# A change to a kernel

A Trainium2 kernel in Tile. Each change is traced through the code before it is run; then its result is given, and at the end why.

## The inputs

From the reference program:

~~~python
D_MODEL = 2048
BATCH = 1
SEQ = 256
DEPTH = 1
D_MIX = D_MODEL
GMLP_WIDTH = D_MIX // 2
GMLP_GROUP = 128
GMLP_HEADS = GMLP_WIDTH // GMLP_GROUP
CHUNK = 128
V_HEAD = 128
MLA_WIDTH = D_MIX - GMLP_WIDTH
MLA_HEADS = MLA_WIDTH // V_HEAD
QK_NOPE = 128
QK_ROPE = 64
Q_RANK = D_MODEL // 4
KV_RANK = D_MODEL // 8
IN_COLS = 2 * GMLP_WIDTH + Q_RANK + KV_RANK + QK_ROPE
D_FF = ((8 * D_MODEL // 3 + 255) // 256) * 256
Q_BLOCK = 128
ROPE_THETA = 10000.0
EPS = 1e-6
N_MOD = 9
kernel_name = "hybrid_gmlp_mla_macaron_adaln_encoder"
_first_inputs = setup_inputs
_narrow_inputs = setup_inputs
~~~

The reference program's inputs, by name, type and shape:

~~~text
x: float32 [1, 256, 2048]
c: float32 [1, 2048]
positions: int32 [1, 256]
w_ada: float32 [1, 2048, 18432]
b_ada: float32 [1, 18432]
ffn1_norm: float32 [1, 2048]
ffn1_w_gate: float32 [1, 2048, 5632]
ffn1_w_up: float32 [1, 2048, 5632]
ffn1_w_down: float32 [1, 5632, 2048]
mix_norm: float32 [1, 2048]
w_in: float32 [1, 2048, 2880]
gmlp_v_norm: float32 [1, 1024]
gmlp_w_s: float32 [1, 8, 128, 128]
gmlp_b_s: float32 [1, 8, 128]
q_lat_norm: float32 [1, 512]
w_uq: float32 [1, 512, 1536]
kv_lat_norm: float32 [1, 256]
w_ukv: float32 [1, 256, 2048]
q_nope_norm: float32 [1, 128]
q_rope_norm: float32 [1, 64]
k_nope_norm: float32 [1, 128]
k_rope_norm: float32 [1, 64]
out_norm_gmlp: float32 [1, 1024]
out_norm_mla: float32 [1, 1024]
w_out: float32 [1, 2048, 2048]
ffn2_norm: float32 [1, 2048]
ffn2_w_gate: float32 [1, 2048, 5632]
ffn2_w_up: float32 [1, 2048, 5632]
ffn2_w_down: float32 [1, 5632, 2048]
final_norm: float32 [1, 2048]
~~~

## The kernel

This version passes the check below. Parts that the changes do not touch are left out, as marked.

~~~python
import math
from contextlib import ExitStack
import concourse.bass as bass
import concourse.tile as tile
from concourse import mybir
from concourse._compat import with_exitstack
F32 = mybir.dt.float32
F32R = mybir.dt.float32r
I32 = mybir.dt.int32
AF = mybir.ActivationFunctionType
ALU = mybir.AluOpType
AX = mybir.AxisListType
PSUM = bass.MemoryType.PSUM
P = 128
D = 2048
T = 256
KT = D // P
FF = 5632
NPG = 22
HALF_PG = 11
FK = 22
GROUPS = (3, 3, 3, 3, 4)
HEADS = 8
EPS = 1e-6
SCALE = (128 + 64) ** -0.5
SH1, SC1, G1, SH2, SC2, G2, SH3, SC3, G3 = range(9)
COLS = {}
_at = 0
for _name, _n in (
    ("b_ada", 144), ("ffn1_norm", 16), ("mix_norm", 16), ("ffn2_norm", 16), ("final_norm", 16),
    ("q_lat_norm", 4), ("kv_lat_norm", 2), ("q_nope_norm", 1), ("k_nope_norm", 1),
    ("out_norm_gmlp", 8), ("out_norm_mla", 8), ("b_s", 8), ("q_rope_norm", 64), ("k_rope_norm", 64),
    ("inv_freq", 64), ("ident", 128), ("c", 16),
):
    COLS[_name] = (_at, _n)
    _at += _n
NCST = _at
def _parts(value, bits, n):
    out = []
    for _ in range(n - 1):
        e = math.floor(math.log2(value))
        q = 2.0 ** (e - bits + 1)
        part = math.floor(value / q) * q
        out.append(part)
        value -= part
    out.append(value)
    return out
TWO_PI_PARTS = _parts(2.0 * math.pi, 11, 4)
@with_exitstack
def encoder_layer(ctx: ExitStack, tc: tile.TileContext, xT, pos, cst, vnorm, w_ada, gu1k, gu1, dn1,
# ... lines 51 to 53 left out
    const = ctx.enter_context(tc.tile_pool(name="const", bufs=1))
    rawp = ctx.enter_context(tc.tile_pool(name="rawp", bufs=5))
    splitp = ctx.enter_context(tc.tile_pool(name="splitp", bufs=3))
    nslot = ctx.enter_context(tc.tile_pool(name="nslot", bufs=1))
    tmp = ctx.enter_context(tc.tile_pool(name="tmp", bufs=2))
    psum = ctx.enter_context(tc.tile_pool(name="psum", bufs=4, space=PSUM))
    h = const.tile([P, KT, T], F32, name="h")
    cs = const.tile([P, NCST], F32, name="cs")
    cb = const.tile([P, D], F32, name="cb")
    mods = const.tile([P, 9, KT], F32, name="mods")
    stats = const.tile([P, 192], F32, name="stats")
    ones_d = const.tile([P, 1], F32, name="ones_d")
    ones_w = const.tile([P, 1], F32, name="ones_w")
    half_m = const.tile([P, 16], F32, name="half_m")
    cosn = const.tile([P, 2, 32], F32, name="cosn")
    sinn = const.tile([P, 2, 32], F32, name="sinn")
    def col(name, a=0, b=None):
        s, n = COLS[name]
        return cs[:, s + a : s + (n if b is None else b)]
    ident = col("ident")
    b_ada = col("b_ada").rearrange("p (m d) -> p m d", m=9)
    sync.dma_start(cs, cst)
    for q in range(4):
        sync.dma_start(h[:, 4 * q : 4 * q + 4], xT[:, 4 * q : 4 * q + 4])
    pool.memset(ones_d, 1.0 / D)
    pool.memset(ones_w, 2.0 / D)
    pool.memset(half_m, -0.5)
    mark = {"stat": 0, "dve": None}
    def stat(n):
        at = mark["stat"]
        mark["stat"] = at + n
        return stats[:, at : at + n]
    def bank(tag, name):
        return psum.tile([P, 512], F32, tag=tag, name=name)
    def mm(out, w, x, start, stop):
        pe.matmul(out, w, x, start=start, stop=stop, skip_group_check=True)
    def mod_col(m, d, pieces=1, pinned=False):
        w = rawp.tile([P, D], F32, tag="raw", name=f"ada{m}_{d}")
        sync.dma_start(w, w_ada[m, d])
        def product():
            acc = mods[:, m, d : d + 1]
            for i in range(pieces):
                sl = slice(i * D // pieces, (i + 1) * D // pieces)
                dve.tensor_tensor_reduce(out=w[:, sl], in0=w[:, sl], in1=cb[:, sl], scale=0.5,
                                         scalar=acc if i else 0.0, op0=ALU.mult, op1=ALU.add, accum_out=acc)
        if pinned:
            with tc.issue_after(mark["dve"].ins):
                product()
        else:
            product()
    def mod_end(m, d0, d1, kind, gain=None):
        v = mods[:, m, d0:d1]
        dve.tensor_tensor(v, v, b_ada[:, m, d0:d1], op=ALU.add)
        if kind == "scale":
            dve.scalar_tensor_tensor(v, v, 1.0, col(gain, d0, d1), op0=ALU.add, op1=ALU.mult)
        elif kind == "gate":
            dve.tensor_scalar(v, v, 0.25, None, op0=ALU.mult)
    plan = []
    for m, kind, gain in ((SC2, "scale", "mix_norm"), (SH2, "shift", None), (G2, "plain", None),
                          (SC3, "scale", "ffn2_norm"), (SH3, "shift", None), (G3, "gate", None)):
        plan += [(m, d, kind, gain) for d in range(KT)]
    def ada(n, pieces=1):
        for _ in range(min(n, len(plan))):
            m, d, kind, gain = plan.pop(0)
            mod_col(m, d, pieces, True)
            if d == KT - 1:
                mod_end(m, 0, KT, kind, gain)
    def split(src, n=D, cut=D // 2):
        raw = rawp.tile([P, D], F32, tag="raw", name="raw")
        sync.dma_start(raw[:, :n], src)
        out = []
        for a, b in ((0, cut), (cut, n)):
            hi = splitp.tile([P, D // 2], F32R, tag="hi", name="whi")[:, : b - a]
            lo = splitp.tile([P, D // 2], F32R, tag="lo", name="wlo")[:, : b - a]
            act.copy(hi, raw[:, a:b])
            mark["dve"] = dve.tensor_tensor(lo, raw[:, a:b], hi.bitcast(F32), op=ALU.subtract)
            out.append((hi, lo))
        return out
    def rstd(ss, n):
        r = stat(n)
        dve.tensor_scalar(ss, ss, EPS, None, op0=ALU.add)
        pool.tensor_tensor(r, ss, half_m[:, :n], op=ALU.pow)
        return r
    class RowNorm:
        def __init__(self, tiles):
            self.acc = tmp.tile([P, T], F32, tag="acc", name="acc")
            self.last = tiles - 1
        def add(self, d, src):
            if d == 0:
                act.activation(self.acc, src, AF.Square)
                return
            sq = tmp.tile([P, T], F32, tag="sq", name="sq")
            act.activation(sq, src, AF.Square)
            if d == self.last:
                self.sq = sq
            else:
                dve.tensor_tensor(self.acc, self.acc, sq, op=ALU.add)
        def done(self, weight):
            ps = bank("aux", "ps_ss")
            for t in range(2):
                tok = slice(t * P, t * P + P)
                mm(ps[:, t : t + 1], self.acc[:, tok], weight, True, False)
                mm(ps[:, t : t + 1], self.sq[:, tok], weight, False, True)
            return spread(ps)
    def spread(ps):
        ss = stat(2)
        dve.tensor_scalar(ss, ps[:, 0:2], EPS, None, op0=ALU.add)
        r = stat(2)
        pool.tensor_tensor(r, ss, half_m[:, :2], op=ALU.pow)
        rb = bank("aux", "ps_rb")
        for t in range(2):
            mm(rb[:, t * P : t * P + P], r[:, t : t + 1].to_broadcast([P, P]), ident, True, True)
        return rb[:, :T]
    def new_n():
        return (nslot.tile([P, KT, T], F32R, tag="nh", name="nh"), nslot.tile([P, KT, T], F32R, tag="nl", name="nl"))
    def make_n(n, rb, d, sh, gs):
        nr = tmp.tile([P, T], F32, tag="nr", name="nr")
        s = mods[:, sh, d : d + 1]
        hi, lo = n[0][:, d], n[1][:, d]
        dve.scalar_tensor_tensor(nr, h[:, d], mods[:, gs, d : d + 1], rb, op0=ALU.mult, op1=ALU.mult)
        act.activation(hi, nr, AF.Identity, bias=s)
        dve.scalar_tensor_tensor(lo, nr, s, hi.bitcast(F32), op0=ALU.add, op1=ALU.subtract)
    def acc_of(banks, f):
        return banks[f // 2][:, (f % 2) * T : (f % 2) * T + T]
    def gu_chunk(w, banks, n, kt0, nk, first, last):
        kts = [range(kt0, kt0 + (nk + 1) // 2), range(kt0 + (nk + 1) // 2, kt0 + nk)]
        for (whi, wlo), ks in zip(w, kts):
            hi, lo = (x.rearrange("p (k f c) -> p k f c", k=len(ks), f=4) for x in (whi, wlo))
            for k, kt in enumerate(ks):
                for f in range(4):
                    o = acc_of(banks, f)
                    mm(o, hi[:, k, f], n[0][:, kt], first and kt == kt0 and f % 2 == 0, False)
                    mm(o, hi[:, k, f], n[1][:, kt], False, False)
            for k, kt in enumerate(ks):
                for f in range(4):
                    mm(acc_of(banks, f), lo[:, k, f], n[0][:, kt], False, last and kt == kt0 + nk - 1)
    def swiglu(ftmp, src, slot):
        g, u = src[:, :T], src[:, T:]
        th = ftmp.tile([P, T], F32, tag="th", name="th")
        s = ftmp.tile([P, T], F32, tag="sg", name="sg")
        a = ftmp.tile([P, T], F32, tag="a", name="a")
        act.activation(th, g, AF.Tanh, scale=0.5)
        dve.scalar_tensor_tensor(s, th, 1.0, g, op0=ALU.add, op1=ALU.mult)
        dve.tensor_tensor(a, s, u, op=ALU.mult)
        act.copy(slot[:, 0], a)
        dve.tensor_tensor(slot[:, 1], a, slot[:, 0].bitcast(F32), op=ALU.subtract)
    def ffn(gu, dn, n, gate, ada_pg, ada_dn, lead, groups, prep, norm, before_down=None):
        with tc.tile_pool(name="actp", bufs=1) as actp, tc.tile_pool(name="ftmp", bufs=2) as ftmp:
            def tag(pg):
                return "acc" if pg % 2 == 0 else "aux"
            def finish(pg, banks, slots):
                for j in range(2):
                    f = pg * 2 + j
                    slot = actp.tile([P, 2, T], F32R, tag=f"a{f % FK}", name=f"s{f}")
                    swiglu(ftmp, banks[j], slot)
                    slots.append(slot)
            def grouped(slots):
                part = {}
                def keep_part(pg, banks):
                    for j in range(2):
                        f = pg * 2 + j
                        part[f] = actp.tile([P, 512], F32, tag=f"a{f % FK}", name=f"p{f}")
                        act.copy(part[f], banks[j])
                banks = [bank(tag(pg), "gu") for pg in range(4) for _ in range(2)]
                for kt in range(GROUPS[0]):
                    scale_n = prep(0, kt)
                    w = split(lead[kt])
                    scale_n()
                    for half in range(2):
                        hi, lo = (x.rearrange("p (f c) -> p f c", f=8) for x in w[half])
                        for f in range(8):
                            o = acc_of(banks, half * 8 + f)
                            mm(o, hi[:, f], n[0][:, kt], kt == 0 and f % 2 == 0, False)
                            mm(o, hi[:, f], n[1][:, kt], False, False)
                        for f in range(8):
                            mm(acc_of(banks, half * 8 + f), lo[:, f], n[0][:, kt], False, kt == GROUPS[0] - 1)
                todo = []
                kt0 = 0
                for kg, nk in enumerate(GROUPS):
                    cuts = [0, nk] if nk <= 4 else [0, (nk + 1) // 2, nk]
                    for pg in range(0 if kg else 4, HALF_PG):
                        todo += [(kg, kt0, pg, a, b) for a, b in zip(cuts, cuts[1:])]
                    kt0 += nk
                def load(kg, kt0, pg, a, b):
                    if a == 0:
                        prep(kg, pg)
                    return split(groups[kg][pg][:, a * 512 : b * 512], (b - a) * 512, (b - a + 1) // 2 * 512)
                w = load(*todo[0])
                for pg in range(4):
                    keep_part(pg, banks[2 * pg : 2 * pg + 2])
                for i, (kg, kt0, pg, a, b) in enumerate(todo):
                    if a == 0:
                        banks = [bank(tag(pg), "gu") for _ in range(2)]
                        if kg:
                            for j in range(2):
                                act.copy(banks[j], part[pg * 2 + j])
                    gu_chunk(w, banks, n, kt0 + a, b - a, kg == 0 and a == 0, b == GROUPS[kg])
                    if i + 1 < len(todo):
                        w = load(*todo[i + 1])
                    if b == GROUPS[kg]:
                        if kg < len(GROUPS) - 1:
                            keep_part(pg, banks)
                        else:
                            finish(pg, banks, slots)
            for half in range(2):
                pgs = range(half * HALF_PG, half * HALF_PG + HALF_PG)
                slots = []
                if lead is not None and half == 0:
                    grouped(slots)
                else:
                    for i, pg in enumerate(pgs):
                        banks = [bank(tag(pg), "gu") for _ in range(2)]
                        for kg in range(4):
                            if half == 0 and pg == 0:
                                prep(kg, pg)
                            w = split(gu[pg - (HALF_PG if lead is not None else 0), kg])
                            if kg < ada_pg[half][i]:
                                ada(1)
                            gu_chunk(w, banks, n, kg * 4, 4, kg == 0, kg == 3)
                        finish(pg, banks, slots)
                for d in range(KT):
                    if half == 0 and before_down:
                        before_down(d)
                    o = bank("acc" if d % 2 else "aux", "dn")[:, :T]
                    for c2 in range(2):
                        w = split(dn[half, d, c2], 11 * P, 6 * P)
                        if c2 < ada_dn[half][d]:
                            ada(1)
                        for part_, k0 in ((0, 0), (1, 6)):
                            hi, lo = (x.rearrange("p (k c) -> p k c", c=P) for x in w[part_])
                            ks = range(6 if part_ == 0 else 5)
                            for k in ks:
# ... lines 286 to 293 left out
    with tc.tile_pool(name="ctmp", bufs=2) as ctmp:
        c = col("c")
        th = ctmp.tile([P, KT], F32, bufs=1, name="thc")
        act.activation(th, c, AF.Tanh, scale=0.5)
# ... lines 298 to 304 left out
        acc = ctmp.tile([P, 4, T], F32, bufs=1, name="accx")
        for q in range(4):
            sq = acc if q == 0 else ctmp.tile([P, 4, T], F32, tag="sqx", name="sqx")
# ... lines 308 to 312 left out
        ps = bank("aux", "ps_x")
# ... lines 314 to 316 left out
        rb = spread(ps)
    def rotary_tables(tmp):
        pi = tmp.tile([P, 2], I32, name="pi")
        pf = tmp.tile([P, 2], F32, name="pf")
# ... lines 321 to 323 left out
        ang = tmp.tile(shp, F32, name="ang")
        kk = tmp.tile(shp, F32, name="kk")
        kh = tmp.tile(shp, F32, name="kh")
        rc = tmp.tile(shp, F32, name="rc")
# ... lines 328 to 331 left out
        big = magic * 2.0 ** 11
        dve.tensor_scalar(kk, ang, 1.0 / (2.0 * math.pi), magic, op0=ALU.mult, op1=ALU.add)
        dve.tensor_scalar(kk, kk, magic, None, op0=ALU.subtract)
        dve.tensor_scalar(kh, kk, big, None, op0=ALU.add)
        dve.tensor_scalar(kh, kh, big, None, op0=ALU.subtract)
        dve.tensor_tensor(kk, kk, kh, op=ALU.subtract)
        for p in TWO_PI_PARTS:
            dve.scalar_tensor_tensor(ang, kh, -p, ang, op0=ALU.mult, op1=ALU.add)
            dve.scalar_tensor_tensor(ang, kk, -p, ang, op0=ALU.mult, op1=ALU.add)
        lim = 3.1415925
        dve.tensor_scalar(rc, ang, math.pi / 2, None, op0=ALU.add)
        dve.tensor_scalar(kk, rc, math.pi, -2.0 * math.pi, op0=ALU.is_gt, op1=ALU.mult)
        dve.tensor_tensor(rc, rc, kk, op=ALU.add)
        dve.tensor_scalar(ang, ang, lim, -lim, op0=ALU.min, op1=ALU.max)
        dve.tensor_scalar(rc, rc, lim, -lim, op0=ALU.min, op1=ALU.max)
        act.activation(sinn, ang, AF.Sin)
        act.activation(cosn, rc, AF.Sin)
    n1 = new_n()
    rb1 = tmp.tile([P, T], F32, tag="sq", name="rb1")
    act.copy(rb1, rb)
    def scale_shift(d):
        mod_end(SC1, d, d + 1, "scale", "ffn1_norm")
        mod_end(SH1, d, d + 1, "shift")
        make_n(n1, rb1, d, SH1, SC1)
    ahead = {}
    at = 0
    for kg, nk in enumerate(GROUPS[:-1]):
        at += nk
        pgs = range(4 if kg == 0 else 0, HALF_PG)
        jobs = [(m, d) for d in range(at, at + GROUPS[kg + 1]) for m in (SC1, SH1)]
        for i, pg in enumerate(pgs):
            ahead[kg, pg] = jobs[i * len(jobs) // len(pgs) : (i + 1) * len(jobs) // len(pgs)]
    lead_in = [True]
    def prep1(kg, pg):
        if lead_in[0]:
            mod_col(SC1, pg)
            mod_col(SH1, pg)
            lead_in[0] = pg < GROUPS[0] - 1
            return lambda: scale_shift(pg)
        for m, d in ahead.get((kg, pg), ()):
            mod_col(m, d)
            if m == SH1:
                scale_shift(d)
    def g1_down(d):
        mod_col(G1, d)
        mod_end(G1, d, d + 1, "gate")
    none = [0] * KT
    norm = RowNorm(KT)
    ffn(gu1, dn1, n1, G1, (none, [3] * 11), (none, [1] * 12 + [0] * 4), gu1k, gu1g, prep1, norm, g1_down)
    rb2 = norm.done(ones_d)
    n2 = new_n()
    with tc.tile_pool(name="mix", bufs=1) as mix, tc.tile_pool(name="mtmp", bufs=1) as mtmp:
        u = mix.tile([P, 2, 1024], F32, name="u")
        vg = mix.tile([P, 2, 1024], F32, name="vg")
        cqT = mix.tile([P, 2, 4, T], F32R, tag="cm", name="cqT")
        ckvT = mix.tile([P, 2, 2, T], F32R, name="ckvT")
        kpeT = mix.tile([P, T], F32, name="kpeT")
        kT = mix.tile([P, 8, T], F32, name="kT")
        vat = mix.tile([P, 2, 1024], F32, name="vat")
        def pair(tag, name, n=512):
            return [bank(tag, name)[:, :n] for _ in range(2)]
        def a_form(w, banks, lhs, kts, first, last):
            per = len(kts) // 2
            for half in range(2):
                hi, lo = (x.rearrange("p (k c) -> p k c", k=per) for x in w[half])
                ks = kts[half * per : half * per + per]
                for i, kt in enumerate(ks):
                    for t in range(2):
                        tok = slice(t * P, t * P + P)
                        mm(banks[t], lhs[0][:, kt, tok], hi[:, i], first and half == 0 and i == 0, False)
                        mm(banks[t], lhs[1][:, kt, tok], hi[:, i], False, False)
                for i, kt in enumerate(ks):
                    for t in range(2):
                        mm(banks[t], lhs[0][:, kt, t * P : t * P + P], lo[:, i], False,
                           last and half == 1 and i == per - 1)
        def proj(i, kg, banks, n_ada, prep=False):
            if prep:
                for d in range(kg * 4, kg * 4 + 4):
                    make_n(n2, rb2, d, SH2, SC2)
            w = split(win_a[i, kg])
            ada(n_ada)
            a_form(w, banks, n2, list(range(kg * 4, kg * 4 + 4)), kg == 0, kg == 3)
        def sumsq(src, acc, n):
            junk = mtmp.tile([P, 512], F32, tag="junk", bufs=2, name="junk")
            act.activation(junk[:, : src.shape[-1]], src, AF.Square, scale=1.0 / math.sqrt(n), accum_out=acc)
        def transpose_split(src, kts, dst, gain):
            for k0 in range(0, kts, 2):
                ps = bank("aux", "tp")
                for k in range(k0, k0 + 2):
                    for t in range(2):
                        o = (k - k0) * T + t * P
                        pe.transpose(ps[:, o : o + P], src[:, t, k * P : k * P + P], ident)
                for k in range(k0, k0 + 2):
                    s = ps[:, (k - k0) * T : (k - k0) * T + T]
                    g = col(gain, k, k + 1)
                    act.activation(dst[0][:, k], s, AF.Identity, scale=g)
                    dve.scalar_tensor_tensor(dst[1][:, k], s, g, dst[0][:, k].bitcast(F32), op0=ALU.mult,
                                             op1=ALU.subtract)
        def rotate(dst, x, heads):
            shp = [P, 2, heads, 32]
            ca, sa = cosn.unsqueeze(2).to_broadcast(shp), sinn.unsqueeze(2).to_broadcast(shp)
            x1, x2 = x[:, :, :, :32], x[:, :, :, 32:]
            p1, p2, p3, p4 = (mtmp.tile(shp, F32, tag=f"p{i}", name=f"p{i}") for i in range(4))
            dve.tensor_tensor(p1, x1, ca, op=ALU.mult)
            dve.tensor_tensor(p2, x2, sa, op=ALU.mult)
            dve.tensor_tensor(p3, x1, sa, op=ALU.mult)
            dve.tensor_tensor(p4, x2, ca, op=ALU.mult)
            dve.tensor_tensor(dst[:, :, :, :32], p1, p2, op=ALU.subtract)
            dve.tensor_tensor(dst[:, :, :, 32:], p3, p4, op=ALU.add)
        banks = pair("acc", "cq")
        for kg in range(4):
            proj(0, kg, banks, 0, True)
        with tc.tile_pool(name="rtmp", bufs=1) as rtmp:
            rotary_tables(rtmp)
        cq = mix.tile([P, 2, 512], F32, tag="g", bufs=2, name="cq")
        ss = stat(2)
        for t in range(2):
            sumsq(banks[t], ss[:, t : t + 1], 512)
        r = rstd(ss, 2)
        for t in range(2):
            act.activation(cq[:, t], banks[t], AF.Identity, scale=r[:, t : t + 1])
        banks = pair("acc", "ckv", 320)
        for kg in range(4):
            w = split(win_b[kg], 1280, 640)
            ada(1)
            a_form(w, banks, n2, list(range(kg * 4, kg * 4 + 4)), kg == 0, kg == 3)
        transpose_split(cq, 4, (cqT[:, 0], cqT[:, 1]), "q_lat_norm")
        ckv = mix.tile([P, 2, 512], F32, tag="g", bufs=2, name="ckv")
        kpd = ckv[:, :, 384:512].rearrange("p t (a b) -> p t a b", a=2)
        ss = stat(4)
        for t in range(2):
            sumsq(banks[t][:, :256], ss[:, t : t + 1], 256)
            sumsq(banks[t][:, 256:], ss[:, 2 + t : 3 + t], 64)
        r = rstd(ss, 4)
        for t in range(2):
            act.activation(ckv[:, t, :256], banks[t][:, :256], AF.Identity, scale=r[:, t : t + 1])
            dve.scalar_tensor_tensor(ckv[:, t, 256:320], banks[t][:, 256:], r[:, 2 + t : 3 + t], col("k_rope_norm"),
                                     op0=ALU.mult, op1=ALU.mult)
        rotate(kpd[:, :, 0:1], ckv[:, :, 256:320].unsqueeze(2), 1)
        dve.tensor_copy(kpd[:, :, 1], kpd[:, :, 0])
        vn = mix.tile([P, 1024], F32, tag="pp", bufs=2, name="vn")
        wsT = mix.tile([P, 8, P], F32, tag="pp", bufs=2, name="wsT")
        ssv = stat(4)
        def gelu_v(i, banks):
            for t in range(2):
                v = vg[:, t, i * 512 : i * 512 + 512]
                act.activation(v, banks[t], AF.Gelu_apprx_tanh)
                sumsq(v, ssv[:, 2 * i + t : 2 * i + t + 1], 1024)
        def gelu_u(i, banks):
            for t in range(2):
                act.activation(u[:, t, i * 512 : i * 512 + 512], banks[t], AF.Gelu_apprx_tanh)
        banks = pair("acc", "v0")
        for kg in range(4):
            proj(1, kg, banks, 1 if kg < 3 else 0)
            if kg == 1:
                ps = bank("aux", "tpk")
                for t in range(2):
                    pe.transpose(ps[:, t * P : t * P + P], kpd[:, t].rearrange("p a b -> p (a b)"), ident)
                act.copy(kpeT, ps[:, :T])
                transpose_split(ckv, 2, (ckvT[:, 0], ckvT[:, 1]), "kv_lat_norm")
        gelu_v(0, banks)
        sync.dma_start(vn, vnorm)
        sync.dma_start(wsT, w_sT)
        def kv_proj(w, g, name):
            banks = pair("aux", name)
            cols = slice(g * 512, g * 512 + 512)
            for i in range(2):
                for t in range(2):
                    tok = slice(t * P, t * P + P)
                    mm(banks[t], ckvT[:, 0, i, tok], w[i][0][:, cols], i == 0, False)
                    mm(banks[t], ckvT[:, 1, i, tok], w[i][0][:, cols], False, False)
            for i in range(2):
                for t in range(2):
                    mm(banks[t], ckvT[:, 0, i, t * P : t * P + P], w[i][1][:, cols], False, i == 1)
            return banks
        def k_group(w, g):
            banks = kv_proj(w, g, "kproj")
            kn = mix.tile([P, 2, 512], F32, tag="g", bufs=2, name="kn")
            ss = stat(8)
            for t in range(2):
                for hd in range(4):
                    sumsq(banks[t][:, hd * P : hd * P + P], ss[:, t * 4 + hd : t * 4 + hd + 1], 128)
            r = rstd(ss, 8)
            for t in range(2):
                dve.tensor_tensor(kn[:, t].rearrange("p (a b) -> p a b", a=4),
                                  banks[t].rearrange("p (a b) -> p a b", a=4),
                                  r[:, t * 4 : t * 4 + 4].unsqueeze(2).to_broadcast([P, 4, P]), op=ALU.mult)
            return kn
        def k_flip(kn, g):
            for h0 in range(0, 4, 2):
                ps = bank("aux", "tpkn")
                for hd in range(2):
                    for t in range(2):
                        o = hd * T + t * P
                        pe.transpose(ps[:, o : o + P], kn[:, t, (h0 + hd) * P : (h0 + hd) * P + P], ident)
                act.activation(kT[:, g * 4 + h0 : g * 4 + h0 + 2].rearrange("p a b -> p (a b)"), ps, AF.Identity,
                               scale=col("k_nope_norm"))
        def v_group(w, g):
            banks = kv_proj(w, g, "vproj")
            for t in range(2):
                act.copy(vat[:, t, g * 512 : g * 512 + 512], banks[t])
        def q_group(g, tag="aux"):
            banks = pair(tag, "qproj", 384)
            w = split(wuq[g], 1536, 768)
            a_form(w, banks, (cqT[:, 0], cqT[:, 1]), [0, 1, 2, 3], True, True)
            qn = mix.tile([P, 2, 512], F32, tag="g", bufs=2, name="qn")
            ss = stat(8)
            for t in range(2):
                for j in range(2):
                    sumsq(banks[t][:, j * P : j * P + P], ss[:, t * 4 + j : t * 4 + j + 1], 128)
                    sumsq(banks[t][:, 256 + j * 64 : 320 + j * 64], ss[:, t * 4 + 2 + j : t * 4 + 3 + j], 64)
            r = rstd(ss, 8)
            for t in range(2):
                for j in range(2):
                    act.activation(qn[:, t, j * P : j * P + P], banks[t][:, j * P : j * P + P], AF.Identity,
                                   scale=r[:, t * 4 + j : t * 4 + j + 1])
                    dve.scalar_tensor_tensor(qn[:, t, 256 + j * 64 : 320 + j * 64],
                                             banks[t][:, 256 + j * 64 : 320 + j * 64],
                                             r[:, t * 4 + 2 + j : t * 4 + 3 + j], col("q_rope_norm"),
                                             op0=ALU.mult, op1=ALU.mult)
            rotate(qn[:, :, 384:512].rearrange("p t (a b) -> p t a b", a=2),
                   qn[:, :, 256:384].rearrange("p t (a b) -> p t a b", a=2), 2)
            return qn
        def q_flip(qn):
            ps = bank("aux", "tpq")
            for j in range(2):
                for t in range(2):
                    o = j * T + t * P
                    pe.transpose(ps[:, o : o + P], qn[:, t, j * P : j * P + P], ident)
            qT = mix.tile([P, 2, T], F32, tag="qT", bufs=2, name="qT")
            act.activation(qT.rearrange("p a b -> p (a b)"), ps, AF.Identity, scale=col("q_nope_norm"))
            ps = bank("aux", "tpr")
            for t in range(2):
                pe.transpose(ps[:, t * P : t * P + P], qn[:, t, 384:512], ident)
            qrT = mix.tile([P, T], F32, tag="qrT", bufs=2, name="qrT")
            act.copy(qrT, ps[:, :T])
            return qT, qrT
        banks = pair("acc", "v1")
        proj(2, 0, banks, 1)
        proj(2, 1, banks, 1)
        w = split(wukv[0])
        kn0 = k_group(w, 0)
        proj(2, 2, banks, 0)
        k_flip(kn0, 0)
        kn1 = k_group(w, 1)
        proj(2, 3, banks, 1)
        gelu_v(1, banks)
        k_flip(kn1, 1)
        w = split(wukv[1])
        v_group(w, 0)
        dve.tensor_tensor(ssv[:, 0:2], ssv[:, 0:2], ssv[:, 2:4], op=ALU.add)
        r = rstd(ssv[:, 0:2], 2)
        for t in range(2):
            dve.scalar_tensor_tensor(vg[:, t], vg[:, t], r[:, t : t + 1], vn, op0=ALU.mult, op1=ALU.mult)
        v_group(w, 1)
        banks = pair("acc", "u0")
        for kg in range(4):
            proj(3, kg, banks, 1 if kg < 3 else 0)
            if kg == 0:
                qs = [q_group(0)]
        gelu_u(0, banks)
        ssA = stat(4)
        def gate(i):
            for t in range(2):
                sl = slice(i * 512, i * 512 + 512)
                dve.tensor_tensor(u[:, t, sl], u[:, t, sl], vg[:, t, sl], op=ALU.mult)
                sumsq(u[:, t, sl], ssA[:, 2 * i + t : 2 * i + t + 1], 1024)
        def rstd2(ss):
            dve.tensor_tensor(ss[:, 0:2], ss[:, 0:2], ss[:, 2:4], op=ALU.add)
            return rstd(ss[:, 0:2], 2)
        for hg in range(2):
            for t in range(2):
                ps = bank("aux", "spat")
                for j in range(4):
                    hd = hg * 4 + j
                    mm(ps[:, j * P : j * P + P], wsT[:, hd], vg[:, t, hd * P : hd * P + P], True, True)
                for j in range(4):
                    hd = hg * 4 + j
                    act.activation(vg[:, t, hd * P : hd * P + P], ps[:, j * P : j * P + P], AF.Identity,
                                   bias=col("b_s", hd, hd + 1))
        gate(0)
        banks = pair("acc", "u1")
        qT = []
        for kg in range(4):
            proj(4, kg, banks, 1 if kg < 3 else 0)
            if kg == 0:
                qT.append(q_flip(qs[0]))
                qs.append(q_group(1))
            if kg == 2:
                qT.append(q_flip(qs[1]))
        gelu_u(1, banks)
        mA = None
        def a_rows():
            rA = rstd2(ssA)
            for i in range(2):
                for t in range(2):
                    sl = slice(i * 512, i * 512 + 512)
                    dve.tensor_scalar(u[:, t, sl], u[:, t, sl], rA[:, t : t + 1], None, op0=ALU.mult)
        def a_flip():
            mA = nslot.tile([P, KT, T], F32R, tag="nl", name="mA")
            transpose_split(u, 8, (mA[:, :8], mA[:, 8:]), "out_norm_gmlp")
            return mA
        mT = mix.tile([P, 8, T], F32, tag="cm", name="mT")
        norm_m = RowNorm(8)
        def head(g, j):
            hd = g * 2 + j
            rows = slice(64 * j, 64 * j + 64)
            qt, qrt = qT[g]
            sc = bank("aux", "sc")
            for t in range(2):
                o = sc[:, t * T : t * T + T]
                mm(o, qt[:, j, t * P : t * P + P], kT[:, hd], True, False)
                mm(o, qrt[rows, t * P : t * P + P], kpeT[rows], False, True)
            mx, sm, rs = stat(2), stat(2), stat(2)
            dve.tensor_reduce(mx, sc.rearrange("p (a b) -> p a b", a=2), axis=AX.X, op=ALU.max)
            dve.tensor_scalar(mx, mx, -SCALE, None, op0=ALU.mult)
            pp = mix.tile([P, 2, 2, T], F32, tag="pp", bufs=2, name="pp")
            for t in range(2):
                act.activation(pp[:, 0, t], sc[:, t * T : t * T + T], AF.Exp, bias=mx[:, t : t + 1], scale=SCALE,
                               accum_out=sm[:, t : t + 1])
            dve.reciprocal(rs, sm)
            for t in range(2):
                act.activation(pp[:, 0, t], pp[:, 0, t], AF.Identity, scale=rs[:, t : t + 1])
            ps = bank("aux", "tpp")
            for kh in range(2):
                for t in range(2):
                    o = kh * T + t * P
                    pe.transpose(ps[:, o : o + P], pp[:, 0, t, kh * P : kh * P + P], ident)
            act.copy(pp[:, 1].rearrange("p a b -> p (a b)"), ps)
            av = bank("aux", "av")[:, :T]
            for kh in range(2):
                mm(av, vat[:, kh, hd * P : hd * P + P], pp[:, 1, kh], kh == 0, kh == 1)
            act.copy(mT[:, hd], av)
            norm_m.add(hd, mT[:, hd])
        def out_pair(part, dp, m, after=None, n_ada=0):
            w = split(wout[part, dp])
            ada(n_ada, 2)
            for e in range(2):
                d = dp * 2 + e
                hi, lo = (x.rearrange("p (k c) -> p k c", k=8) for x in w[e])
                o = bank("acc", "wo")[:, :T]
                for k in range(8):
                    mm(o, hi[:, k], m[:, k], k == 0, False)
                    mm(o, hi[:, k], m[:, 8 + k], False, False)
                for k in range(8):
                    mm(o, lo[:, k], m[:, k], False, k == 7)
                dve.scalar_tensor_tensor(h[:, d], o, mods[:, G2, d : d + 1], h[:, d], op0=ALU.mult, op1=ALU.add)
                if after:
                    after(d, h[:, d])
        gate(1)
        a_rows()
        qs.append(q_group(2, "acc"))
        mA = a_flip()
        head(0, 0)
        qs.append(q_group(3, "acc"))
        head(0, 1)
        out_pair(0, 0, mA, None, 1)
        qT.append(q_flip(qs[2]))
        head(1, 0)
        out_pair(0, 1, mA, None, 2)
        qT.append(q_flip(qs[3]))
        head(1, 1)
        out_pair(0, 2, mA, None, 2)
        head(2, 0)
        out_pair(0, 3, mA, None, 2)
        head(2, 1)
        out_pair(0, 4, mA, None, 2)
        head(3, 0)
        out_pair(0, 5, mA, None, 2)
        head(3, 1)
        out_pair(0, 6, mA, None, 2)
        rbm = norm_m.done(ones_w)
        mM = nslot.tile([P, KT, T], F32R, tag="nh", name="mM")
        for k in range(8):
            hr = tmp.tile([P, T], F32, tag="nr", name="hr")
            g = col("out_norm_mla", k, k + 1)
            dve.tensor_tensor(hr, rbm, mT[:, k], op=ALU.mult)
            act.activation(mM[:, k], hr, AF.Identity, scale=g)
            dve.scalar_tensor_tensor(mM[:, 8 + k], hr, g, mM[:, k].bitcast(F32), op0=ALU.mult, op1=ALU.subtract)
        out_pair(0, 7, mA, None, 1)
        norm = RowNorm(KT)
        for dp in range(8):
            out_pair(1, dp, mM, norm.add, 1 if dp < 5 else 0)
        ada(len(plan) - KT)
    rb3 = norm.done(ones_d)
    n3 = new_n()
    def prep3(kg, pg):
        for d in range(kg * 4, kg * 4 + 4):
            make_n(n3, rb3, d, SH3, SC3)
    norm = RowNorm(KT)
    ffn(gu2, dn2, n3, G3, ([0] + [2] * 8 + [0] * 2, none), (none, none), None, None, prep3, norm)
    rb = norm.done(ones_d)
    with tc.tile_pool(name="fin", bufs=1) as fin:
        o = fin.tile([P, KT, T], F32, name="o")
        rbs = fin.tile([P, T], F32, name="rbs")
        by_pool = (2, 5, 8, 11, 14)
        for d in by_pool:
            act.activation(h[:, d], h[:, d], AF.Identity, scale=col("final_norm", d, d + 1))
        act.copy(rbs, rb)
        for d in range(KT):
            if d in by_pool:
                pool.tensor_tensor(o[:, d], h[:, d], rbs, op=ALU.mult)
            else:
                dve.scalar_tensor_tensor(o[:, d], h[:, d], col("final_norm", d, d + 1), rb, op0=ALU.mult, op1=ALU.mult)
            if d % 2:
                sync.dma_start(outT[:, d - 1 : d + 1], o[:, d - 1 : d + 1])
# ... lines 738 to 741 left out
    def columns(v, n):
        return v.reshape(n, P).T
    def rows(v):
        return np.broadcast_to(v.reshape(1, -1), (P, v.size))
    def gate_up(g, u):
        w = np.stack([g.reshape(4, 4, P, NPG, 2, P), u.reshape(4, 4, P, NPG, 2, P)], axis=5)
        return keep(w.transpose(3, 0, 2, 1, 4, 5, 6).reshape(NPG, 4, P, D))
    def down(w):
        return keep(w.reshape(2, 2, 11, P, KT, P).transpose(0, 4, 1, 3, 2, 5).reshape(2, KT, 2, P, 11 * P))
# ... lines 751 to 768 left out
    gu1 = gate_up(a["ffn1_w_gate"][0], a["ffn1_w_up"][0])
    k_major = gu1[:HALF_PG].reshape(HALF_PG, 4, P, 4, 512).transpose(1, 3, 0, 2, 4).reshape(KT, HALF_PG, P, 512)
    gu1k = keep(k_major[: GROUPS[0], :4].transpose(0, 2, 1, 3).reshape(GROUPS[0], P, D))
    starts = np.cumsum((0,) + GROUPS)
    gu1g = {
        f"gu1_{g}": keep(k_major[starts[g] : starts[g + 1]].transpose(1, 2, 0, 3).reshape(HALF_PG, P, GROUPS[g] * 512))
        for g in range(len(GROUPS))
    }
# ... lines 777 to 795 left out
def kernel(**inputs):
# ... lines 797 to 803 left out
    for name, a in _layout(inputs).items():
        arrays[f"in_{name}_dram"] = a
        args.append(nc.dram_tensor(f"in_{name}_dram", a.shape, _mybir.dt.from_np(a.dtype), kind="ExternalInput").ap())
    out = nc.dram_tensor("out_0_dram", (P, KT, T), F32, kind="ExternalOutput").ap()
# ... lines 808 to 813 left out
~~~

## The check

Each version is built for the chip and then run in the instruction-level simulator with its race detector on. The run must end, and the outputs must be finite and agree with the reference within bounds. A version can fail by a data race, a semaphore race, a deadlock, NaN or inf, wrong values, a read of memory that it has not written, or a refusal by the build. The simulator fills memory that was never written with NaN and refuses most reads of bytes that still belong to an earlier tile. Tile gives a tile its slot at its first write; tiles of one tag take their slots in the order in which the code first writes them, while other ready work may be reordered; a deadlock over slots is found when the kernel is built. The race detector takes semaphore waits and drains, with what follows from them, as order. Queue order serves between TensorE's matmuls and transposes, except in the row-tile case below; on another engine it does not order a compute instruction's write after an earlier compute instruction's read, whatever the distance. It also counts as data races, when nothing orders them, two engines on one PSUM bank and 32-partition quadrant, reads included; two matmuls from different row tiles of one tiling mode into one bank and quadrant; and two Pool instructions in which different Q7 cores both read or both write the same 16 partitions, the cores being counted from each operand's start partition. A wait on an engine's compute instruction covers its earlier compute instructions. Most reads of SBUF or PSUM bytes last written under another tensor's name are refused, padding included.

## Change 1, to the kernel above

~~~diff
--- before.py
+++ after.py
@@ -20,6 +20,11 @@
 HALF_PG = 11
 FK = 22
 GROUPS = (3, 3, 3, 3, 4)
+EARLY = 8
+ADA_UP1 = (3,) * 11
+ADA_DOWN1 = (1,) * 12 + (0,) * 4
+ADA_MIX = {"ckv": (1, 1, 1, 1), "v0": (1, 1, 1, 0), "v1": (1, 1, 0, 1), "u0": (1, 1, 1, 0), "u1": (1, 1, 1, 0),
+           "outA": (0, 0, 1, 1, 1, 0, 0, 0), "outM": (0,) * 8}
 HEADS = 8
 EPS = 1e-6
 SCALE = (128 + 64) ** -0.5
@@ -78,7 +83,7 @@
     pool.memset(ones_d, 1.0 / D)
     pool.memset(ones_w, 2.0 / D)
     pool.memset(half_m, -0.5)
-    mark = {"stat": 0, "dve": None}
+    mark = {"stat": 0, "dve": None, "act": None}
     def stat(n):
         at = mark["stat"]
         mark["stat"] = at + n
@@ -109,15 +114,16 @@
         elif kind == "gate":
             dve.tensor_scalar(v, v, 0.25, None, op0=ALU.mult)
     plan = []
-    for m, kind, gain in ((SC2, "scale", "mix_norm"), (SH2, "shift", None), (G2, "plain", None),
-                          (SC3, "scale", "ffn2_norm"), (SH3, "shift", None), (G3, "gate", None)):
-        plan += [(m, d, kind, gain) for d in range(KT)]
+    for m, kind, gain, d0, d1 in ((SC2, "scale", "mix_norm", 0, KT), (SH2, "shift", None, 0, KT),
+                                  (G2, "plain", None, 0, KT), (SC3, "scale", "ffn2_norm", 0, EARLY),
+                                  (SH3, "shift", None, 0, EARLY), (G3, "gate", None, 0, KT)):
+        plan += [(m, d, (m, d0, d1, kind, gain) if d == d1 - 1 else None) for d in range(d0, d1)]
     def ada(n, pieces=1):
         for _ in range(min(n, len(plan))):
-            m, d, kind, gain = plan.pop(0)
+            m, d, end = plan.pop(0)
             mod_col(m, d, pieces, True)
-            if d == KT - 1:
-                mod_end(m, 0, KT, kind, gain)
+            if end:
+                mod_end(*end)
     def split(src, n=D, cut=D // 2):
         raw = rawp.tile([P, D], F32, tag="raw", name="raw")
         sync.dma_start(raw[:, :n], src)
@@ -125,7 +131,7 @@
         for a, b in ((0, cut), (cut, n)):
             hi = splitp.tile([P, D // 2], F32R, tag="hi", name="whi")[:, : b - a]
             lo = splitp.tile([P, D // 2], F32R, tag="lo", name="wlo")[:, : b - a]
-            act.copy(hi, raw[:, a:b])
+            mark["act"] = act.copy(hi, raw[:, a:b])
             mark["dve"] = dve.tensor_tensor(lo, raw[:, a:b], hi.bitcast(F32), op=ALU.subtract)
             out.append((hi, lo))
         return out
@@ -150,10 +156,9 @@
                 dve.tensor_tensor(self.acc, self.acc, sq, op=ALU.add)
         def done(self, weight):
             ps = bank("aux", "ps_ss")
-            for t in range(2):
-                tok = slice(t * P, t * P + P)
-                mm(ps[:, t : t + 1], self.acc[:, tok], weight, True, False)
-                mm(ps[:, t : t + 1], self.sq[:, tok], weight, False, True)
+            for src, first in ((self.acc, True), (self.sq, False)):
+                for t in range(2):
+                    mm(ps[:, t : t + 1], src[:, t * P : t * P + P], weight, first and t == 0, not first)
             return spread(ps)
     def spread(ps):
         ss = stat(2)
@@ -162,7 +167,7 @@
         pool.tensor_tensor(r, ss, half_m[:, :2], op=ALU.pow)
         rb = bank("aux", "ps_rb")
         for t in range(2):
-            mm(rb[:, t * P : t * P + P], r[:, t : t + 1].to_broadcast([P, P]), ident, True, True)
+            pe.transpose(rb[:, t * P : t * P + P], r[:, t : t + 1].to_broadcast([P, P]), ident)
         return rb[:, :T]
     def new_n():
         return (nslot.tile([P, KT, T], F32R, tag="nh", name="nh"), nslot.tile([P, KT, T], F32R, tag="nl", name="nl"))
@@ -207,13 +212,31 @@
                     slot = actp.tile([P, 2, T], F32R, tag=f"a{f % FK}", name=f"s{f}")
                     swiglu(ftmp, banks[j], slot)
                     slots.append(slot)
+            def keep_part(part, pg, banks):
+                for j in range(2):
+                    f = pg * 2 + j
+                    part[f] = actp.tile([P, 512], F32, tag=f"a{f % FK}", name=f"p{f}")
+                    act.copy(part[f], banks[j])
+            def take_part(part, pg, banks):
+                for j in range(2):
+                    act.copy(banks[j], part[pg * 2 + j])
+            def in_two_passes(slots):
+                part = {}
+                for kgs in (range(EARLY // 4), range(EARLY // 4, 4)):
+                    for pg in range(HALF_PG):
+                        banks = [bank(tag(pg), "gu") for _ in range(2)]
+                        for kg in kgs:
+                            prep(kg, pg)
+                            w = split(gu[pg, kg])
+                            if kg and kg == kgs[0]:
+                                take_part(part, pg, banks)
+                            gu_chunk(w, banks, n, kg * 4, 4, kg == 0, kg == 3)
+                        if kgs[0]:
+                            finish(pg, banks, slots)
+                        else:
+                            keep_part(part, pg, banks)
             def grouped(slots):
                 part = {}
-                def keep_part(pg, banks):
-                    for j in range(2):
-                        f = pg * 2 + j
-                        part[f] = actp.tile([P, 512], F32, tag=f"a{f % FK}", name=f"p{f}")
-                        act.copy(part[f], banks[j])
                 banks = [bank(tag(pg), "gu") for pg in range(4) for _ in range(2)]
                 for kt in range(GROUPS[0]):
                     scale_n = prep(0, kt)
@@ -240,32 +263,29 @@
                     return split(groups[kg][pg][:, a * 512 : b * 512], (b - a) * 512, (b - a + 1) // 2 * 512)
                 w = load(*todo[0])
                 for pg in range(4):
-                    keep_part(pg, banks[2 * pg : 2 * pg + 2])
+                    keep_part(part, pg, banks[2 * pg : 2 * pg + 2])
                 for i, (kg, kt0, pg, a, b) in enumerate(todo):
                     if a == 0:
                         banks = [bank(tag(pg), "gu") for _ in range(2)]
                         if kg:
-                            for j in range(2):
-                                act.copy(banks[j], part[pg * 2 + j])
+                            take_part(part, pg, banks)
                     gu_chunk(w, banks, n, kt0 + a, b - a, kg == 0 and a == 0, b == GROUPS[kg])
                     if i + 1 < len(todo):
                         w = load(*todo[i + 1])
                     if b == GROUPS[kg]:
                         if kg < len(GROUPS) - 1:
-                            keep_part(pg, banks)
+                            keep_part(part, pg, banks)
                         else:
                             finish(pg, banks, slots)
             for half in range(2):
                 pgs = range(half * HALF_PG, half * HALF_PG + HALF_PG)
                 slots = []
-                if lead is not None and half == 0:
-                    grouped(slots)
+                if half == 0:
+                    (grouped if lead is not None else in_two_passes)(slots)
                 else:
                     for i, pg in enumerate(pgs):
                         banks = [bank(tag(pg), "gu") for _ in range(2)]
                         for kg in range(4):
-                            if half == 0 and pg == 0:
-                                prep(kg, pg)
                             w = split(gu[pg - (HALF_PG if lead is not None else 0), kg])
                             if kg < ada_pg[half][i]:
                                 ada(1)
@@ -344,8 +364,9 @@
         dve.tensor_tensor(rc, rc, kk, op=ALU.add)
         dve.tensor_scalar(ang, ang, lim, -lim, op0=ALU.min, op1=ALU.max)
         dve.tensor_scalar(rc, rc, lim, -lim, op0=ALU.min, op1=ALU.max)
-        act.activation(sinn, ang, AF.Sin)
-        act.activation(cosn, rc, AF.Sin)
+        with tc.issue_after(mark["act"].ins):
+            act.activation(sinn, ang, AF.Sin)
+            act.activation(cosn, rc, AF.Sin)
     n1 = new_n()
     rb1 = tmp.tile([P, T], F32, tag="sq", name="rb1")
     act.copy(rb1, rb)
@@ -373,11 +394,11 @@
             if m == SH1:
                 scale_shift(d)
     def g1_down(d):
-        mod_col(G1, d)
+        mod_col(G1, d, 1, True)
         mod_end(G1, d, d + 1, "gate")
     none = [0] * KT
     norm = RowNorm(KT)
-    ffn(gu1, dn1, n1, G1, (none, [3] * 11), (none, [1] * 12 + [0] * 4), gu1k, gu1g, prep1, norm, g1_down)
+    ffn(gu1, dn1, n1, G1, (none, ADA_UP1), (none, ADA_DOWN1), gu1k, gu1g, prep1, norm, g1_down)
     rb2 = norm.done(ones_d)
     n2 = new_n()
     with tc.tile_pool(name="mix", bufs=1) as mix, tc.tile_pool(name="mtmp", bufs=1) as mtmp:
@@ -453,7 +474,7 @@
         banks = pair("acc", "ckv", 320)
         for kg in range(4):
             w = split(win_b[kg], 1280, 640)
-            ada(1)
+            ada(ADA_MIX["ckv"][kg])
             a_form(w, banks, n2, list(range(kg * 4, kg * 4 + 4)), kg == 0, kg == 3)
         transpose_split(cq, 4, (cqT[:, 0], cqT[:, 1]), "q_lat_norm")
         ckv = mix.tile([P, 2, 512], F32, tag="g", bufs=2, name="ckv")
@@ -482,7 +503,7 @@
                 act.activation(u[:, t, i * 512 : i * 512 + 512], banks[t], AF.Gelu_apprx_tanh)
         banks = pair("acc", "v0")
         for kg in range(4):
-            proj(1, kg, banks, 1 if kg < 3 else 0)
+            proj(1, kg, banks, ADA_MIX["v0"][kg])
             if kg == 1:
                 ps = bank("aux", "tpk")
                 for t in range(2):
@@ -567,14 +588,14 @@
             act.copy(qrT, ps[:, :T])
             return qT, qrT
         banks = pair("acc", "v1")
-        proj(2, 0, banks, 1)
-        proj(2, 1, banks, 1)
+        proj(2, 0, banks, ADA_MIX["v1"][0])
+        proj(2, 1, banks, ADA_MIX["v1"][1])
         w = split(wukv[0])
         kn0 = k_group(w, 0)
-        proj(2, 2, banks, 0)
+        proj(2, 2, banks, ADA_MIX["v1"][2])
         k_flip(kn0, 0)
         kn1 = k_group(w, 1)
-        proj(2, 3, banks, 1)
+        proj(2, 3, banks, ADA_MIX["v1"][3])
         gelu_v(1, banks)
         k_flip(kn1, 1)
         w = split(wukv[1])
@@ -586,7 +607,7 @@
         v_group(w, 1)
         banks = pair("acc", "u0")
         for kg in range(4):
-            proj(3, kg, banks, 1 if kg < 3 else 0)
+            proj(3, kg, banks, ADA_MIX["u0"][kg])
             if kg == 0:
                 qs = [q_group(0)]
         gelu_u(0, banks)
@@ -613,7 +634,7 @@
         banks = pair("acc", "u1")
         qT = []
         for kg in range(4):
-            proj(4, kg, banks, 1 if kg < 3 else 0)
+            proj(4, kg, banks, ADA_MIX["u1"][kg])
             if kg == 0:
                 qT.append(q_flip(qs[0]))
                 qs.append(q_group(1))
@@ -663,9 +684,9 @@
                 mm(av, vat[:, kh, hd * P : hd * P + P], pp[:, 1, kh], kh == 0, kh == 1)
             act.copy(mT[:, hd], av)
             norm_m.add(hd, mT[:, hd])
-        def out_pair(part, dp, m, after=None, n_ada=0):
+        def out_pair(part, dp, m, after=None):
             w = split(wout[part, dp])
-            ada(n_ada, 2)
+            ada(ADA_MIX["outM" if part else "outA"][dp], 2)
             for e in range(2):
                 d = dp * 2 + e
                 hi, lo = (x.rearrange("p (k c) -> p k c", k=8) for x in w[e])
@@ -685,21 +706,21 @@
         head(0, 0)
         qs.append(q_group(3, "acc"))
         head(0, 1)
-        out_pair(0, 0, mA, None, 1)
+        out_pair(0, 0, mA)
         qT.append(q_flip(qs[2]))
         head(1, 0)
-        out_pair(0, 1, mA, None, 2)
+        out_pair(0, 1, mA)
         qT.append(q_flip(qs[3]))
         head(1, 1)
-        out_pair(0, 2, mA, None, 2)
+        out_pair(0, 2, mA)
         head(2, 0)
-        out_pair(0, 3, mA, None, 2)
+        out_pair(0, 3, mA)
         head(2, 1)
-        out_pair(0, 4, mA, None, 2)
+        out_pair(0, 4, mA)
         head(3, 0)
-        out_pair(0, 5, mA, None, 2)
+        out_pair(0, 5, mA)
         head(3, 1)
-        out_pair(0, 6, mA, None, 2)
+        out_pair(0, 6, mA)
         rbm = norm_m.done(ones_w)
         mM = nslot.tile([P, KT, T], F32R, tag="nh", name="mM")
         for k in range(8):
@@ -708,18 +729,40 @@
             dve.tensor_tensor(hr, rbm, mT[:, k], op=ALU.mult)
             act.activation(mM[:, k], hr, AF.Identity, scale=g)
             dve.scalar_tensor_tensor(mM[:, 8 + k], hr, g, mM[:, k].bitcast(F32), op0=ALU.mult, op1=ALU.subtract)
-        out_pair(0, 7, mA, None, 1)
+        out_pair(0, 7, mA)
         norm = RowNorm(KT)
         for dp in range(8):
-            out_pair(1, dp, mM, norm.add, 1 if dp < 5 else 0)
+            out_pair(1, dp, mM, norm.add)
         ada(len(plan) - KT)
     rb3 = norm.done(ones_d)
     n3 = new_n()
+    rb3s = tmp.tile([P, T], F32, tag="acc", name="rb3s")
+    act.copy(rb3s, rb3)
+    ahead3 = {}
+    cut = EARLY // 4
+    for chunks, jobs in (
+        ([(kg, pg) for pg in range(1, HALF_PG) for kg in range(cut)],
+         [(m, d) for d in range(EARLY, KT) for m in (SC3, SH3)]),
+        ([(kg, pg) for pg in range(HALF_PG) for kg in range(cut, 4)], [None] * len(plan)),
+    ):
+        for i, at in enumerate(chunks):
+            ahead3[at] = jobs[i * len(jobs) // len(chunks) : (i + 1) * len(jobs) // len(chunks)]
     def prep3(kg, pg):
-        for d in range(kg * 4, kg * 4 + 4):
-            make_n(n3, rb3, d, SH3, SC3)
+        if pg == 0 and kg < cut:
+            for d in range(kg * 4, kg * 4 + 4):
+                make_n(n3, rb3, d, SH3, SC3)
+        for job in ahead3.get((kg, pg), ()):
+            if job is None:
+                ada(1)
+                continue
+            m, d = job
+            mod_col(m, d, 1, True)
+            if m == SH3:
+                mod_end(SC3, d, d + 1, "scale", "ffn2_norm")
+                mod_end(SH3, d, d + 1, "shift")
+                make_n(n3, rb3s, d, SH3, SC3)
     norm = RowNorm(KT)
-    ffn(gu2, dn2, n3, G3, ([0] + [2] * 8 + [0] * 2, none), (none, none), None, None, prep3, norm)
+    ffn(gu2, dn2, n3, G3, (none, none), (none, none), None, None, prep3, norm)
     rb = norm.done(ones_d)
     with tc.tile_pool(name="fin", bufs=1) as fin:
         o = fin.tile([P, KT, T], F32, name="o")
~~~

### Trace

1. The diff, in order.
   - Constants: `EARLY = 8`, `ADA_UP1`, `ADA_DOWN1`, `ADA_MIX`.
   - `mark` gains `"act"`, set in `split`.
   - `plan` entries carry an end tuple; SC3 and SH3 are listed only for d 0..7.
   - `RowNorm.done` interleaves two token halves in the `ps_ss` bank.
   - `spread` uses `pe.transpose` into `ps_rb`.
   - `keep_part` and `take_part` are hoisted; `in_two_passes` is added (tags `a0`..`a21`, `acc`/`aux` banks).
   - The Sin activations are wrapped in `issue_after`; `g1_down` is pinned.
   - The `ada` counts become tables.
   - `rb3s` (tmp tag `acc`), `ahead3` and a new `prep3` are added.

2. Plan arithmetic. Entries: 16+16+16+8+8+16 = 80. `ADA_UP1` takes 3·11 = 33 and `ADA_DOWN1` takes 12, so 45 are gone before `n2`. SC2 and SH2 need the first 32, so they are ended. "ckv" brings 49, and G2 ends at 48, before any `out_pair`. v0 gives 52, v1 55, u0 58, u1 61, outA 64. SC3 early is entries 48..55 and SH3 early 56..63, so both ends (`d == d1 - 1`, d = 7) are issued by outA. Sixteen remain, `ada(len(plan) - KT)` is `ada(0)`, and `[None] * len(plan)` has 16. The count closes exactly.

3. `RowNorm.done`. Does the t = 1 accumulation lose its start? Sequence: acc t=0 start=True, acc t=1 start=False, sq t=0, sq t=1. The Trainium skill's PSUM page says a first_mm clears the bits of the whole bank over the quadrants written, and a later matmul overwrites where the bit is clear. So column 1 is overwritten by acc t=1, then both columns accumulate sq. No second start clears column 0 midway. Values are as before.

4. `spread`. The old product gives out[i,j] = r[j] with `ident`; the transpose of `r` broadcast gives in[j,i] = r[j]. Input, identity and output are F32, so dtypes match. Each writes its own 128 columns and accumulates nothing, so the second one clearing bits harms no sum. Closed.

5. `issue_after` targets. `rotary_tables` runs after `proj(0, 3, ...)`, whose `split` set `mark["act"]`; `g1_down` and `prep3` run after many splits. Each edge points from an instruction already traced to a later one on the same engine, so the edges alone close no cycle. The Sin inputs `ang`, `rc` still come from DVE with Tile's own waits.

6. `prep3` jobs. First table: chunks (1,0),(1,1)..(10,0),(10,1) by page and kg, 20 of them, and 16 jobs (SC3,8),(SH3,8)..(SH3,15). i = 0 gives 0:0, empty; i = 1 gives 0:1, (SC3,8); i = 19 gives 15:16, (SH3,15). SC3 precedes SH3 for every d, and at SH3 both `mod_end` calls run and then `make_n`. So `n3` 8..15 is complete within pass 1. Second table: 22 chunks, 16 Nones; the last slice is 21·16//22 = 15 to 16, so G3's gate end is traced in pass 2 before the down phase reads it.

7. Who writes what `make_n` reads early? At pg = 0, kg 0 and 1: d 0..7 with SC3/SH3 0..7 ended in step 2, and `rb3` still in its aux bank. For d 8..15: `rb3s`, written by `act.copy(rb3s, rb3)`, and `h[:, d]`, which from here to the final norm changes only in the later down phase. The gain slice is `col(gain, d, d+1)`, right for each d.

8. `rb3s` in tag `acc`, bufs 2. Could it block? First writes: ffn1 acc, norm_m acc, mix acc, `rb3s`, ffn2 acc. `rb3s` takes the slot freed by norm_m's `done`; ffn2's acc takes the mix norm's, released once `ps_ss` was computed. Shape [P, T] is the same. No deadlock.

9. `in_two_passes`, pass 1. pg 0: two `acc` banks; kg 0 starts with f even, so f = 0 clears the bank and writes columns 0..255, and f = 1 overwrites 256..511. kg 1 accumulates. `keep_part` then copies 512 columns to `a0`, `a1`. `last` is `kg == 3`, so no stop flag comes before this read. Is that a fault? The skill says last_mm has no observable effect and permits a synchronised read mid-group; `skip_group_check=True` is given, and Tile orders the ACT read after the matmuls. Closed as far as the code shows.

10. Pass 2, the sharper question: `take_part` writes the bank by ACT, then matmuls have start=False throughout. The skill states that ACT does not set the bits, so every column must still be set by earlier matmuls. Before ffn2, `wo` banks set only columns 0..255, `ps_ss` two columns, `ps_rb` at most 256. Pass 1 has 6 even pages, 12 `acc` tiles on 4 slots, and 5 odd pages, 10 `aux` tiles on 4 slots. Taken in rotation, every slot receives a start and full 512-column coverage over all four quadrants. Nothing else takes a bank between the passes (`prep3` uses none). In pass 2 no start occurs, so bits stay set: pg 0, pg 5 and pg 10 all add to the restored half. The remaining dependence is that slots rotate rather than one idling through pass 1.

11. Slots of `actp`. `part[f]` uses `a{f}`; in pass 2 `take_part` reads it, matmuls follow, and `swiglu` writes the new tile in the same tag. The chain ACT read → matmul → DVE → `act.copy(slot...)` orders the reuse. pg 10 uses f 20, 21; 22 tags suffice. The size is 2048 bytes per partition either way, so no growth.

12. Deadlock over `raw` (5), `hi`/`lo` (3). A chunk adds at most one `mod_col` tile; its product hangs behind an older split. A split's fourth half waits for the previous chunk's matmuls, which need earlier copies and subtracts, the columns that `make_n` writes and, in pass 2, the earlier `take_part`. `take_part` for pg 0 waits for banks released by pass 1's `keep_part`. `rb3` frees its aux bank after pg 0's `make_n` and the copy. No cycle.

13. Names. Both `keep_part` calls in `grouped` pass `part`; `out_pair` calls drop the count consistently; rebinding `at` and `cut` in the outer function touches no closure that reads them. The last lines of ffn and parts of `_layout` are left out, and nothing rests on them.

14. Forecast: no step leads to a failure. The riskiest new access is the start=False accumulation after `take_part`, closed by pass 1's `kg == 0` start and full-width coverage of every bank in the two tags. A small chance of wrong values remains there.

Verdict before the run: it passes the check (chance of passing: 87 in 100).

### Result

The version passed the check.

## Why change 1 passed

A near version read memory that it had not written, or went out of bounds:

~~~text
RuntimeError: Attempt to read data for sbuf tensor nh_12424 (id: 1646) accessed memory that's potentially conflicting with
  - mM_11775 (line 722, id: 1576)
~~~

From that version to this one (the hunks that bear on the fault; 12 others are left out):

~~~diff
--- before.py
+++ after.py
@@ -736,11 +739,22 @@
     rb3s = tmp.tile([P, T], F32, tag="acc", name="rb3s")
     act.copy(rb3s, rb3)
-    jobs3 = [(m, d) for d in range(EARLY, KT) for m in (SC3, SH3)]
+    ahead3 = {}
+    cut = EARLY // 4
+    for chunks, jobs in (
+        ([(kg, pg) for pg in range(1, HALF_PG) for kg in range(cut)],
+         [(m, d) for d in range(EARLY, KT) for m in (SC3, SH3)]),
+        ([(kg, pg) for pg in range(HALF_PG) for kg in range(cut, 4)], [None] * len(plan)),
+    ):
+        for i, at in enumerate(chunks):
+            ahead3[at] = jobs[i * len(jobs) // len(chunks) : (i + 1) * len(jobs) // len(chunks)]
     def prep3(kg, pg):
-        if pg == 0 and kg < EARLY // 4:
+        if pg == 0 and kg < cut:
             for d in range(kg * 4, kg * 4 + 4):
                 make_n(n3, rb3, d, SH3, SC3)
-        elif kg < EARLY // 4 and jobs3 and (pg * EARLY // 4 + kg) % 4:
-            m, d = jobs3.pop(0)
+        for job in ahead3.get((kg, pg), ()):
+            if job is None:
+                ada(1)
+                continue
+            m, d = job
             mod_col(m, d, 1, True)
             if m == SH3:
@@ -748,6 +762,4 @@
                 mod_end(SH3, d, d + 1, "shift")
                 make_n(n3, rb3s, d, SH3, SC3)
-        elif kg >= EARLY // 4:
-            ada(1)
     norm = RowNorm(KT)
     ffn(gu2, dn2, n3, G3, (none, none), (none, none), None, None, prep3, norm)
~~~

The place most easily broken is the completion of `n3` for d 8 to 15, which now happens inside the first pass of `in_two_passes`.

In this version `ahead3` spreads 16 jobs over 20 chunks by `jobs[i * len(jobs) // len(chunks) : (i + 1) * len(jobs) // len(chunks)]`. The slices partition the list: i = 0 takes none, and i = 19, the chunk with kg = 1 and pg = 10, takes job 15, (SH3, 15). So `make_n` runs for every d before the second pass reads kt 8 to 15.

The near version popped a job only when `(pg * EARLY // 4 + kg) % 4` was nonzero. That is (2·pg + kg) % 4. For pg 1 to 10, an odd page pops twice and an even page once: 5·2 + 5·1 = 15. The sixteenth job, (SH3, 15), never ran, so `make_n` for d = 15 was never issued. The second pass then read `nh` at kt 15. That tag has one slot, last held by `mM`, and the message names exactly `nh` and `mM`. The column, kt 15, comes from the count and is not in the message.

The deciding rule comes from the check: most reads of bytes last written under another tensor's name are refused. The 12 other hunks of the near diff are not printed; the count uses only the printed ones.

On a chip. No chip run of this version is shown, and a pass in the simulator leaves that open.

The trace in hindsight. The forecast was right. Step 6 decided it: its slices recount correctly, 16 jobs over 20 chunks and 16 Nones over 22, and it concludes that `n3` 8..15 is complete in pass 1.

Step 13 is false in "touches no closure that reads them": `prep3` reads `cut` in `kg < cut`. It is harmless, since `cut` is bound once, to 2, before `prep3` is defined.

Step 12 is false in "A split's fourth half": `split` writes two halves; the fourth `hi` tile belongs to the next split.

Step 14 ranked the start=False accumulation as riskiest, while the near run broke at the coverage step 6 checks. Step 10's doubt about an idle bank slot is settled by this simulator run. Step 6's count for `n3` rests on no left-out line. Step 13's "nothing rests on them" is too strong, though: step 7's claim of when `h[:, d]` changes rests on the left-out end of `ffn`.

To carry over. When loads of a buffer are spread over loop trips by a condition or a slice table, count the trips that really take a job against the jobs, down to the last index, before the first pass that reads the whole buffer.
